# A change to a kernel

A Trainium2 kernel in raw Bass. Each change is traced through the code before it is run; then its result is given, and at the end why.

## The inputs

From the reference program:

~~~python
D_MODEL = 2048
BATCH = 1
SEQ = 256
DEPTH = 1
PLE_DIM = 256
D_MIX = D_MODEL
MLSTM_HEADS = 4
MLSTM_HEAD_DIM = (D_MIX // 2) // MLSTM_HEADS
MLSTM_WIDTH = MLSTM_HEADS * MLSTM_HEAD_DIM
MLSTM_CHUNK = 64
FOX_HEADS = 8
FOX_HEAD_DIM = (D_MIX - MLSTM_WIDTH) // FOX_HEADS
FOX_WIDTH = FOX_HEADS * FOX_HEAD_DIM
FOX_BLOCK = 128
D_FF = ((8 * D_MODEL // 3 + 255) // 256) * 256
CONV_WIDTH = 3
EPS = 1e-6
IN_SIZES = (MLSTM_WIDTH, MLSTM_WIDTH, MLSTM_WIDTH, MLSTM_WIDTH, MLSTM_HEADS, MLSTM_HEADS,
            FOX_WIDTH, FOX_WIDTH, FOX_WIDTH, FOX_HEADS)
IN_TOTAL = sum(IN_SIZES)
CHUNK = 64
LEFT_CHUNKS = 8
BAND = LEFT_CHUNKS + 1
N_HEADS = 16
HEAD_DIM = 64
ATTN_WIDTH = N_HEADS * HEAD_DIM
MAX_REL = 128
POOL_WINDOWS = (2, 4, 8, 16)
N_POOL_GROUPS = len(POOL_WINDOWS)
POOL_WIDTH = D_MODEL // 2
POOL_GROUP = POOL_WIDTH // N_POOL_GROUPS
IN_WIDTH = 3 * ATTN_WIDTH + POOL_WIDTH + 2 * D_MODEL
D_FF_2 = ((8 * D_MODEL + 3 * 256 - 1) // (3 * 256)) * 256
def setup_inputs(seed=0):
    out = dict(first_inputs(seed))
    for name, value in second_inputs(seed + 1).items():
        if name != "x":
            out[name + "_2"] = value
    return out
def setup_inputs(seed=0):
    import zlib
    import numpy as np
    out = dict(_drawn_inputs(seed))
    spreads = {}
    factors = {'mlstm_out_g': 6.953,
     'fox_q_g': 8.0,
     'fox_k_g': 8.0,
     'ffn_norm_g': 3.861,
     'conv_b': 5.473,
     'ple_norm_g': 64.0,
     'norm_mix_2': 7.353,
     'rel_bias_2': 30.205,
     'pool_scale_2': 21.942,
     'norm_ffn_2': 22.087,
     'norm_final_2': 7.413}
    for name, (base, spread) in spreads.items():
        noise = np.random.default_rng([zlib.crc32(name.encode()), seed]).standard_normal(out[name].shape)
        drawn = base * np.exp(spread * noise) if base else spread * noise
        out[name] = __import__('jax').numpy.asarray(drawn.astype(out[name].dtype))
    for name, factor in factors.items():
        out[name] = (out[name] * factor).astype(out[name].dtype)
    return out
~~~

## The kernel

This version passes the check below. Parts that the changes do not touch are left out, as marked.

~~~python
from contextlib import ExitStack
import concourse.bass as bass
from concourse import mybir
F32 = mybir.dt.float32
F32R = mybir.dt.float32r
ALU = mybir.AluOpType
ACT = mybir.ActivationFunctionType
AX = mybir.AxisListType
ds = bass.ds
P = 128
SLOTS = 4
KS = 2
W = 512
NEG = -1.0e30
EPS = 1.0e-6
def sandwich_kernel(nc, A, out, bias_scratch):
    S, D = A["x"].shape[1:]
    T = S // P
    KD = D // P
# ... lines 20 to 24 left out
    FF = A["w_down"].shape[1]
    KF = FF // P
# ... lines 27 to 37 left out
    assert PLE == KS * P and AD == 64 and MAXREL == P and PG == 2 * P and G * PG == D // 2
# ... lines 39 to 52 left out
        v = w_in2[k * P:(k + 1) * P, 0:4 * AW]
        return v.rearrange("p (j b c) -> p b j c", j=4, c=P)[:, ds(b, 1)].rearrange("p o j c -> p (o j) c")
    PHASES = {
        "init": (0, 0, 1, (0, 0, 4, 3)),
# ... lines 57 to 63 stand in the diff
        "rel": (AH // 4, 16, 2, (AH // 2, AH, AH, AH // 2 + G)),
        "mix": (2 * NB, 12, 1, (1, 1, 0, 0)),
        "out2": (NB // 2, 16, 1, (1, 1, 0, 0)),
        "up2": (FF // W, 16, 1, (0, 0, 0, 0)),
        "down2": (NB // 2, KF, 1, (0, 0, 0, 0)),
    }
    STAGE0, PAIR0, LAND0, DMAS = {}, {}, {}, {}
    USE0 = [{}, {}, {}, {}]
    stage = pair = land = 0
    use = [0, 0, 0, 0]
    for name, (pairs, stages, dmas, uses) in PHASES.items():
        STAGE0[name], PAIR0[name], LAND0[name], DMAS[name] = stage, pair, land, dmas
        for b in range(4):
            USE0[b][name] = use[b]
# ... lines 78 to 80 left out
    T1, T2, X1, X2 = range(4)
    class Window:
        def __init__(self, phase, i, first, stages, par, width=W, pair=None):
# ... lines 84 to 90 left out
        def slot(self, j):
            return (self.first + j) % SLOTS
        def stages_to(self, j):
            return self.i * self.per + (self.stage0 + self.first + j + 1)
        def landed(self, j):
            per_turn = 16 * self.dmas
            return self.i * (per_turn * self.per // SLOTS) + (self.land0 + per_turn * ((self.first + j) // SLOTS + 1))
        def end(self):
            return self.stages_to(self.n - 1)
    def pair_windows(phase, i, width=W):
# ... lines 101 to 108 left out
    def proj_windows():
        return [Window("proj", 0, n, 1, n % 2, pair=n // 2) for n in range(NB)]
    RES0 = {"out": NB, "gate": NB + 1, "mix": NB + 2, "out2": NB + 3}
    BLOCKS0 = {"out": 0, "down": NB - 1, "gate": 2 * NB - 1, "mix": 3 * NB - 2, "out2": 4 * NB - 3}
# ... lines 113 to 119 stand in the diff
        def sem(name):
            return ctx.enter_context(nc.semaphore(name))
        sb("gap_before_weights", [P, 480])
        raw = sb("raw", [P, SLOTS, KS, W])
        whi = sb("whi", [P, SLOTS, KS, W], F32R)
        wlo = sb("wlo", [P, SLOTS, KS, W], F32R)
# ... lines 126 to 128 left out
        xt = sb("xt", [P, KD, 2, S], F32R)
        xt_hi, xt_lo = xt[:, :, 0], xt[:, :, 1]
# ... lines 131 to 134 left out
        convs = sb("convs", [P, 4 * KF])
        sumsq = sb("sumsq", [P, 6, T, NB])
        meansq = sb("meansq", [P, 6, T])
        rstd = sb("rstd", [P, 6, T])
# ... lines 139 to 141 left out
        M_MS, M_RS, M_COMB, M_DEN, M_RDEN = (small[:, 2 * n:2 * n + 2] for n in range(5))
# ... lines 143 to 146 left out
        A_MX, A_NMX, A_SUM, A_RINV = (small[:, 28 + 4 * n:32 + 4 * n] for n in range(4))
# ... lines 148 to 153 left out
        def group(tensors, where):
            return [sb(name, shape, dt, where) for name, shape, dt in tensors]
        with ExitStack() as start:
            gain_rows, conv_rows, bias_ext = group([
                ("gain_rows", [P, P], F32), ("conv_rows", [2 * KF, 2, P], F32), ("bias_ext", [AH, EXT], F32)], start)
        with ExitStack() as ple:
            p_s, pt_hi, pt_lo = group([
                ("p_s", [P, T, PLE], F32), ("pt_hi", [P, KS, S], F32R), ("pt_lo", [P, KS, S], F32R)], ple)
        with ExitStack() as rel:
            inv_count, u_sum, btile = group([("inv_count", [P, G, S], F32), ("u_sum", [P, 2, S], F32),
                                             ("btile", [P, 2, 2, 2, P], F32)], rel)
        with ExitStack() as mix:
            sgb, merged, sga = group([
                ("sgb", [P, T, W], F32), ("merged", [P, T, W], F32), ("sga", [P, T, W], F32)], mix)
# ... lines 168 to 175 stand in the diff
                pp, sg_s = group([("pp", [P, T, D], F32), ("sg_s", [P, T, W], F32)], embed)
            mt_hi, mt_lo, s_s, rqk_s, rp_s, rpt_s, dt_s, pw, turned = group([
                ("mt_hi", [P, KD, S], F32R), ("mt_lo", [P, KD, S], F32R),
# ... lines 179 to 181 left out
        (yt_hi, yt_lo, wg_raw, wg_both, bias_bc, gl, lsx, crow, cols, em, rows_bc, mask_m, mask_f,
         qk_s, v_s, so_s, qkt_s, dw_s, pt_s, y_s, f_s, fqk_s, fsq_s, fqt_s, fkt_s, fg_s, fp_s, fpt_s) = group([
# ... lines 184 to 192 left out
            ("f_s", [P, 2, T, 3 * FD], F32), ("fqk_s", [P, T, 2 * FD], F32), ("fsq_s", [P, T, 2 * FD], F32),
            ("fqt_s", [P, S], F32), ("fkt_s", [P, S], F32), ("fg_s", [P, S + P], F32),
            ("fp_s", [P, S + P], F32), ("fpt_s", [P, S + P], F32)], ctx)
# ... lines 196 to 202 stand in the diff
        hi_made = sem("hi_made")
        lo_made = sem("lo_made")
        stage_used = sem("stage_used")
        acc_read = [sem(f"acc_read{par}") for par in range(2)]
        bank_read = [sem(f"bank_read{b}") for b in range(4)]
# ... lines 208 to 212 left out
        rstd_done = sem("rstd_done")
# ... lines 214 to 270 left out
        f_probs = sem("f_probs")
        f_pturned = sem("f_pturned")
        f_out = sem("f_out")
# ... lines 274 to 283 stand in the diff
        conv_step = sem("conv_step")
        hid_act = sem("hid_act")
        hid_hi = sem("hid_hi")
        hid_lo = sem("hid_lo")
# ... lines 288 to 326 left out
        block = ctx.enter_context(nc.Block())
        def reached(eng, semaphore, count):
            if isinstance(count, int) and count <= 0:
                return
            eng.wait_ge(semaphore, count)
        @block.sync
        def _(sp):
# ... lines 334 to 336 left out
            def load(w, view, wait_apart=False, after={}):
                for j in range(w.n):
# ... lines 339 to 342 left out
                    for ks, src in view(j):
                        sp.dma_start(raw[:, s, ks, 0:w.width], src).then_inc(raw_landed[s], 16)
# ... lines 345 to 416 left out
        def _(act):
            def hi(w, after={}):
                for j in range(w.n):
                    s = w.slot(j)
                    act.wait_ge(raw_landed[s], w.landed(j))
                    reached(act, stage_used, w.stages_to(j) - SLOTS)
                    act.activation(whi[:, s, :, 0:w.width], raw[:, s, :, 0:w.width], ACT.Copy).then_inc(hi_made, 1)
                    for piece in after.get(j, []):
                        piece()
# ... lines 426 to 432 left out
            def split(phase, dst, gain):
                r = RES0[phase]
                for kk in range(4):
                    act.wait_ge(res_turned, 2 * r + 1 + kk // 2)
                    k = 4 * (NB - 1) + kk
                    scale = 1.0 if gain is None else gains[:, gain + k:gain + k + 1]
                    act.activation(dst[:, ds(k, 1), :].rearrange("p o c -> p (o c)"), bank[kk // 2][:, (kk % 2) * S:(kk % 2 + 1) * S], ACT.Copy,
                                   scale=scale).then_inc(split_hi, 1)
            def split_blocks(phase, n, dst, gain, home=None):
                act.wait_ge(blocks_turned, n + (BLOCKS0[phase] + 1))
                if gain is None:
                    act.activation(dst[:, ds(4 * n, 4), :], blocks_of[phase][:], ACT.Copy).then_inc(blocks_hi, 1)
# ... lines 445 to 453 left out
            act.activation(gains[:, 0:KD], bank[X1][:, 0:KD], ACT.Copy).then_inc(bank_read[X1], 1)
# ... lines 455 to 457 left out
            def start_half(n, half_):
                act.wait_ge(res_turned, 2 * n + half_ + 1)
                for kk in range(2):
                    k = 4 * n + 2 * half_ + kk
                    act.activation(xt_hi[:, k, :], start_bank[n % 2][half_][:, kk * S:(kk + 1) * S], ACT.Copy,
                                   scale=gains[:, g_mix + k:g_mix + k + 1]).then_inc(split_hi, 1)
# ... lines 464 to 470 left out
            def gate_w_split():
                act.wait_ge(gate_w_landed, 16 * 8)
                act.activation(wg_both[:, :, 0:NG], wg_raw[:], ACT.Copy).then_inc(gate_w_hi, 1)
            def gains_copy():
                act.wait_ge(gains_turned, 1)
                act.activation(gains[:, KD:NGAIN], bank[X1][:, KD:NGAIN], ACT.Copy)
                act.activation(convs[:, :], bank[X1][:, P:P + 4 * KF], ACT.Copy).then_inc(bank_read[X1], 1)
            def logits_exp():
                act.wait_ge(logit_step, 2)
                act.activation(lsx[:, 2], lsx[:, 1], ACT.Exp, scale=-1.0).then_inc(logit_exp, 1)
            def em_exp():
                act.wait_ge(bank_read[X1], USE0[X1]["init"] + 4)
                act.activation(em[:, :, :], cols[:, :, MH:2 * MH], ACT.Exp, scale=-1.0).then_inc(em_made, 1)
            def m_evac_qk(w):
                act.wait_ge(rstd_done, 1)
                act.wait_ge(stage_used, w.end())
                act.activation(qk_s[:, 0, :], acc[0][0][:], ACT.Copy, scale=rstd[:, 0, 0:1]).then_inc(acc_read[0], 1)
            def m_exp(h):
                act.wait_ge(m_decay, h + 1)
                act.activation(dw_s[:, 0:S], dw_s[:, 0:S], ACT.Exp, bias=cols[:, 0, ds(h, 1)]).then_inc(m_weight, 1)
                act.activation(dw_s[:, S:S + P], dw_s[:, S:S + P], ACT.Exp, bias=cols[:, 1, ds(h, 1)]).then_inc(m_weight, 1)
            def m_gate(h, w):
                act.wait_ge(stage_used, w.end())
                for t in range(T):
                    act.activation(so_s[:, t, :], acc[1][t][:, MD:2 * MD], ACT.Sigmoid,
                                   scale=rstd[:, 0, t:t + 1]).then_inc(m_so, 1)
            def m_squares(h):
                act.wait_ge(m_rden, h + 1)
                for t in range(T):
                    reached(act, m_sq, T * h + t)
                    act.activation(sq_out[:, 0:MD], bank[T1 + t][:, 0:MD], ACT.Square,
                                   scale=M_RDEN[:, t:t + 1], accum_out=M_MS[:, t:t + 1]).then_inc(m_sq, 1)
            def m_split(h):
                act.wait_ge(m_yturned, h + 1)
                for d in range(2):
                    act.activation(yt_hi[:, ds(2 * h + d, 1), :].rearrange("p o c -> p (o c)"), bank[T2][:, d * S:(d + 1) * S], ACT.Copy,
                                   scale=gains[:, ds(2 * h + (g_mlstm + d), 1)]).then_inc(m_yhi, 1)
# ... lines 508 to 526 left out
            def f_evac(b, w):
                act.wait_ge(stage_used, w.end())
                act.activation(f_s[:, w.par, 0, :], acc[w.par][0][:, 0:3 * FD], ACT.Copy,
                               scale=rstd[:, 0, 0:1]).then_inc(acc_read[w.par], 1)
            def f_copy_qt(b):
                act.wait_ge(f_turned, b + 1)
                act.activation(fqt_s[:], bank[T1][:, 0:S], ACT.Copy, scale=gains[:, g_fq:g_fq + 1]).then_inc(f_qt, 1)
                act.activation(fkt_s[:], bank[T1][:, S:2 * S], ACT.Copy, scale=gains[:, g_fk:g_fk + 1]).then_inc(bank_read[T1], 1)
# ... lines 535 to 539 left out
            def f_copy_pt(b):
                act.wait_ge(f_pturned, b + 1)
                act.activation(fpt_s[:], bank[T2][:, 0:S + P], ACT.Copy).then_inc(bank_read[T2], 1)
            def f_split(b):
                act.wait_ge(f_out, b + 1)
                act.activation(yt_hi[:, ds(b + MW // P, 1), :].rearrange("p o c -> p (o c)"), bank[X2][:, 0:S], ACT.Copy).then_inc(f_yhi, 1)
# ... lines 546 to 558 left out
            with act.Fori(1, FH // 2) as i:
                _, before = fox_w(i - 1)
                w0, w1 = fox_w(i)
                hi(w0, fox_pieces(2 * i - 1, before, 2 * i - 2))
                hi(w1, fox_pieces(2 * i, w0, 2 * i - 1))
            def residual(phase, n, w, dst, gain):
                after = {3: [lambda: square(phase, n, acc_read[w.par], 2 * w.block + 2)]}
# ... lines 566 to 574 left out
            _, before = fox_w(FH // 2 - 1)
            hi(ws[0], {1: [lambda: f_softmax(FH - 2)], 3: [lambda: f_evac(FH - 1, before), lambda: f_copy_pt(FH - 2)],
                       4: [lambda: f_split(FH - 2), lambda: f_copy_qt(FH - 1)], 6: [lambda: f_softmax(FH - 1)],
                       7: [lambda: f_copy_pt(FH - 1), lambda: f_split(FH - 1)]})
# ... lines 579 to 589 stand in the diff
                act.wait_ge(stage_used, w.end())
                for t in range(T):
# ... lines 592 to 598 stand in the diff
            def glu_evac(i, w):
                norm = NORM["out2"]
                act.wait_ge(rstd_done, norm + 1)
                act.wait_ge(acc_read[1], 2 * w.block)
                act.wait_ge(stage_used, w.end())
                for t in range(T):
                    act.activation(a_s[:, t, :], acc[0][t][:], ACT.Silu, scale=rstd[:, norm, t:t + 1]).then_inc(acc_read[0], 1)
            def glu_split(i):
                act.wait_ge(glu_turned, i + 1)
                act.activation(ht_hi[:, ds(4 * i, 4), :], blocks_of["up2"][:], ACT.Copy).then_inc(glu_hi, 1)
# ... lines 609 to 621 stand in the diff
            with act.Fori(1, FF // W) as i:
                ffn("up", i, ffn_tail("up", i - 1))
            ws = [w for i in range(NB // 2) for w in pair_windows("down", i)]
            hi(ws[0], {**ffn_tail("up", FF // W - 1), 9: [lambda: up_split(FF // W - 1)]})
            def p_split():
                act.wait_ge(p_turned, 1)
                act.activation(pt_hi[:].rearrange("p a b -> p (a b)"), bank[X1][:], ACT.Copy).then_inc(p_hi, 1)
            for n in range(1, NB):
                pieces = residual("down", n - 1, ws[n - 1], xt_hi, g_ple)
                if n == 1:
                    pieces[9] = [p_split]
                hi(ws[n], pieces)
            before = ws[-1]
            for w in proj_windows():
                hi(w)
            def pp_evac(n):
                w = proj_windows()[n]
                act.wait_ge(stage_used, w.end())
                act.activation(pp[:, 0, n * W:(n + 1) * W], acc[w.par][0][:], ACT.Copy).then_inc(acc_read[w.par], 1)
# ... lines 641 to 643 left out
            def gate_sigmoid(n, w):
                act.wait_ge(rstd_done, NORM["down"] + 1)
                act.wait_ge(stage_used, w.end())
                reached(act, res_done, T * n)
                for t in range(T):
                    act.activation(sg_s[:, t, :], acc[w.par][t][:], ACT.Sigmoid,
                                   scale=rstd[:, NORM["down"], t:t + 1]).then_inc(acc_read[w.par], 1)
# ... lines 651 to 664 left out
            def r_evac(b, w):
                act.wait_ge(rstd_done, NORM["gate"] + 1)
                act.wait_ge(stage_used, w.end())
                act.activation(s_s[:, w.par, 0, :], acc[w.par][0][:], ACT.Copy,
                               scale=rstd[:, NORM["gate"], 0:1]).then_inc(acc_read[w.par], 1)
            def r_softmax(b):
                act.wait_ge(r_nmax, b + 1)
                for hh in range(2):
                    act.activation(rp_s[:, hh, 0:P], rp_s[:, hh, 0:P], ACT.Exp, bias=A_NMX[:, 2 * hh:2 * hh + 1],
                                   accum_out=A_SUM[:, 2 * hh:2 * hh + 1]).then_inc(r_exp, 1)
                    act.activation(rp_s[:, hh, P:P + S], rp_s[:, hh, P:P + S], ACT.Exp,
                                   bias=A_NMX[:, 2 * hh + 1:2 * hh + 2],
                                   accum_out=A_SUM[:, 2 * hh + 1:2 * hh + 2]).then_inc(r_exp, 1)
            def r_copy_pt(b):
                act.wait_ge(r_pturned, 2 * b + 1)
                act.activation(rpt_s[:, 0, :], bank[T1][:, 0:S + P], ACT.Copy).then_inc(bank_read[T1], 1)
            def r_split(b):
                act.wait_ge(r_out, b + 1)
                act.activation(xt_hi[:, ds(b, 1), :].rearrange("p o c -> p (o c)"), bank[X1][:, 0:S], ACT.Copy).then_inc(r_yhi, 1)
            def pool_split(g):
                act.wait_ge(y_pool, g + 1)
                for e in range(2):
                    act.activation(xt_hi[:, ds(2 * g + (AW // P + e), 1), :].rearrange("p o c -> p (o c)"), bank[X2][:, e * S:(e + 1) * S],
                                   ACT.Copy, scale=gains[:, ds(2 * g + (g_pool + e), 1)]).then_inc(y_phi, 1)
# ... lines 689 to 704 left out
            def sig(n, w, dst, used):
                act.wait_ge(stage_used, w.end())
                reached(act, *used)
                for t in range(T):
                    act.activation(dst[:, t, :], acc[w.par][t][:], ACT.Sigmoid,
                                   scale=rstd[:, NORM["gate"], t:t + 1]).then_inc(acc_read[w.par], 1)
# ... lines 711 to 732 left out
            act.wait_ge(stage_used, ws[0].stages_to(0))
            act.dma_start(gfin[:], A["norm_final_2"].rearrange("(o c) -> o c", o=1).partition_broadcast(P).rearrange("p o c -> p (o c)")).then_inc(gfin_landed, 16)
# ... lines 735 to 737 left out
            def last_scale(t):
                act.wait_ge(last_rstd, t + 1)
                act.activation(xres[:, t, 0:W], xres[:, t, 0:W], ACT.Copy, scale=rstd[:, norm, t:t + 1]).then_inc(out_left[t], 1)
# ... lines 741 to 743 left out
        def _(dve):
            def lo(w, after={}):
                for j in range(w.n):
                    s = w.slot(j)
                    dve.wait_ge(hi_made, w.stages_to(j))
                    dve.tensor_tensor(wlo[:, s, :, 0:w.width], raw[:, s, :, 0:w.width],
                                      whi[:, s, :, 0:w.width].bitcast(F32), ALU.subtract).then_inc(lo_made, 1)
                    for piece in after.get(j, []):
                        piece()
            def flat(ap):
                return ap.rearrange("p o c -> p (o c)")
            def split(phase, dst_hi, dst_lo, gain):
                r = RES0[phase]
                for kk in range(4):
                    dve.wait_ge(split_hi, 4 * r + 2 * (kk // 2) + 2)
                    k = 4 * (NB - 1) + kk
                    src = bank[kk // 2][:, (kk % 2) * S:(kk % 2 + 1) * S]
                    high = flat(dst_hi[:, ds(k, 1), :]).bitcast(F32)
                    low = flat(dst_lo[:, ds(k, 1), :])
                    scale = 1.0 if gain is None else gains[:, gain + k:gain + k + 1]
# ... lines 764 to 766 left out
            def turn_blocks(src, dst, part, made):
                row = src.rearrange("p t (k b c) -> p t k b c", b=P // B, c=B)[B * part:B * part + B]
                col = dst[:].rearrange("p k (t q r) -> p t k q r", t=T, r=B)
                for b in range(P // B):
                    done = dve.transpose(col[B * b:B * b + B, :, :, part, :], row[:, :, :, b, :])
                if part == P // B - 1:
                    done.then_inc(made, 1)
# ... lines 774 to 792 left out
            def add(n, w):
# ... lines 794 to 898 left out
            def m_mean(h):
                dve.wait_ge(m_sq, T * h + T)
                dve.tensor_scalar(M_MS, M_MS, 1.0 / MD, EPS, ALU.mult, ALU.add).then_inc(m_eps, 1)
# ... lines 902 to 950 left out
            def f_evac(b, w):
                dve.wait_ge(stage_used, w.end())
                dve.tensor_scalar(f_s[:, w.par, 1, :], acc[w.par][1][:, 0:3 * FD], rstd[:, 0, 1:2], None, ALU.mult)\
                    .then_inc(acc_read[w.par], 1)
            def f_meansq(b, w):
                dve.wait_ge(acc_read[w.par], 2 * w.block + 2)
# ... lines 957 to 969 left out
            def f_row_bias(b):
# ... lines 971 to 975 left out
                dve.scalar_tensor_tensor(fg_s[:, P:P + S], row, cols[:, 1, ds(b + 2 * MH, 1)], mask_f[:, P:P + S],
                                         ALU.add, ALU.add).then_inc(f_biased, 1)
            def f_logits(b):
# ... lines 979 to 982 left out
                dve.wait_ge(bank_read[X1], USE0[X1]["fox"] + b + 1)
# ... lines 984 to 993 left out
            def f_split(b):
                dve.wait_ge(f_yhi, b + 1)
                dve.tensor_tensor(flat(yt_lo[:, ds(b + MW // P, 1), :]), bank[X2][:, 0:S],
                                  flat(yt_hi[:, ds(b + MW // P, 1), :]).bitcast(F32), ALU.subtract).then_inc(bank_read[X2], 1)
# ... lines 998 to 1017 left out
            def residual(phase, n, w, dst_hi, dst_lo, gain, final=False):
                after = {3: [lambda: add(n, w)]}
                if n < NB - 1:
                    after.update(turn_parts(phase, n, of_x(n), acc_read[w.par], 2 * w.block + 2))
# ... lines 1022 to 1032 left out
            lo(ws[0], {0: [lambda: f_logits(FH - 2)], 2: [lambda: f_normalise(FH - 2)],
                       3: [lambda: f_evac(FH - 1, before), lambda: f_meansq(FH - 1, before)],
                       4: [lambda: f_scale_qk(FH - 1, before), lambda: f_split(FH - 2)],
                       5: [lambda: f_row_bias(FH - 1)], 6: [lambda: f_logits(FH - 1), lambda: f_normalise(FH - 1)],
                       7: [lambda: f_split(FH - 1)]})
# ... lines 1038 to 1073 stand in the diff
                dve.tensor_tensor(hid[:], a_part, hid[:], ALU.mult).then_inc(hid_made, 1)
            def glu_product(i, a, w):
                dve.wait_ge(acc_read[0], 2 * a.block + 2)
                dve.wait_ge(stage_used, w.end())
                for t in range(T):
                    dve.scalar_tensor_tensor(g_s[:, t, :], acc[1][t][:], rstd[:, NORM["out2"], t:t + 1], a_s[:, t, :],
                                             ALU.mult, ALU.mult).then_inc(acc_read[1], 1)
            def glu_turn(i, q):
                if q == 0:
                    dve.wait_ge(acc_read[1], 2 * (PAIR0["up2"] + i) + 2)
                turn_blocks(g_s[:], blocks_of["up2"], q, glu_turned)
            def glu_split(i):
                dve.wait_ge(glu_hi, i + 1)
                dve.tensor_tensor(ht_lo[:, ds(4 * i, 4), :], blocks_of["up2"][:], ht_hi[:, ds(4 * i, 4), :].bitcast(F32),
                                  ALU.subtract).then_inc(glu_lo, 1)
            def ffn_split(i):
                dve.wait_ge(hid_hi, i + 1)
                dve.tensor_tensor(ht_lo[:, ds(4 * i, 4), :], hid[:], ht_hi[:, ds(4 * i, 4), :].bitcast(F32), ALU.subtract)\
                    .then_inc(hid_lo, 1)
# ... lines 1093 to 1112 stand in the diff
                                  pt_hi[:].rearrange("p a b -> p (a b)").bitcast(F32), ALU.subtract).then_inc(bank_read[X1], 1)
            for n in range(1, NB):
                pieces = residual("down", n - 1, ws[n - 1], xt_hi, xt_lo, g_ple)
                if n == 1:
                    pieces[10] = [p_split]
                lo(ws[n], pieces)
            before = ws[-1]
            for n, w in enumerate(proj_windows()):
                if n == NB - 1:
                    add(NB - 1, before)
                lo(w)
            def pp_evac(n):
                w = proj_windows()[n]
                dve.wait_ge(stage_used, w.end())
                dve.tensor_copy(pp[:, 1, n * W:(n + 1) * W], acc[w.par][1][:]).then_inc(acc_read[w.par], 1)
            def last_turn(q):
                turn_part(q, "last_down", of_x(NB - 1), acc_read[before.par], 2 * before.block + 2)
# ... lines 1130 to 1134 left out
            def gate_add(n, w):
                dve.wait_ge(acc_read[w.par], 2 * w.block + 2)
                dve.wait_ge(acc_read[n % 2], 2 * proj_windows()[n].block + 2)
                for t in range(T):
                    dve.tensor_tensor(sg_s[:, t, :], sg_s[:, t, :], pp[:, t, n * W:(n + 1) * W], ALU.mult).then_inc(gated, 1)
                for t in range(T):
                    dve.wait_ge(gated, T * n + t + 1)
                    x = xres[:, t, n * W:(n + 1) * W]
                    dve.tensor_tensor(x, x, sg_s[:, t, :], ALU.add).then_inc(res_done, 1)
# ... lines 1144 to 1159 left out
            def r_evac(b, w):
                dve.wait_ge(rstd_done, NORM["gate"] + 1)
                dve.wait_ge(stage_used, w.end())
                dve.tensor_scalar(s_s[:, w.par, 1, :], acc[w.par][1][:], rstd[:, NORM["gate"], 1:2], None, ALU.mult)\
                    .then_inc(acc_read[w.par], 1)
            def r_turn(b, w):
                dve.wait_ge(acc_read[w.par], 2 * w.block + 2)
# ... lines 1167 to 1172 left out
            def r_pool(b, par):
# ... lines 1174 to 1177 left out
                dve.wait_ge(bank_read[T2], USE0[T2]["rel"] + 2 * b + 1)
                src = dt_s[:, par, :]
                for n in range(g + 1):
                    shift, dst = 2 ** n, u_sum[:, n % 2, :]
                    dve.tensor_copy(dst[:, 0:shift], src[:, 0:shift])
                    dve.tensor_tensor(dst[:, shift:S], src[:, shift:S], src[:, 0:S - shift], ALU.add).then_inc(u_step, 1)
                    steps += 1
                    dve.wait_ge(u_step, steps)
                    src = dst
                dve.wait_ge(counts_made, 1)
                dve.tensor_tensor(src, src, inv_count[:, g, :], ALU.mult).then_inc(u_step, 1)
                dve.wait_ge(u_step, steps + 1)
                dve.tensor_tensor(dt_s[:, par, :], src, dt_s[:, par, :], ALU.subtract).then_inc(u_step, 1)
            def r_maxima(b, par, use):
                dve.wait_ge(btile_made, b + 1)
                for hh in range(2):
# ... lines 1194 to 1196 left out
                    dve.scalar_tensor_tensor(rp_s[:, hh, P:P + S].rearrange("p (k t) -> p k t", k=2),
                                             bank[X1 + hh][:, P:P + S].rearrange("p (k t) -> p k t", k=2), AD ** -0.5,
                                             btile[:, par, hh, :, ::-1], ALU.mult, ALU.add).then_inc(bank_read[X1 + hh], 1)
                dve.wait_ge(bank_read[X1], USE0[X1]["rel"] + 2 * b + 1)
                dve.wait_ge(bank_read[X2], USE0[X2]["rel"] + use + 1)
# ... lines 1202 to 1219 left out
            def r_split(b):
                dve.wait_ge(r_yhi, b + 1)
                dve.tensor_tensor(flat(xt_lo[:, ds(b, 1), :]), bank[X1][:, 0:S],
                                  flat(xt_hi[:, ds(b, 1), :]).bitcast(F32), ALU.subtract).then_inc(bank_read[X1], 1)
            def pool_split(g):
# ... lines 1225 to 1230 left out
                done.then_inc(bank_read[X2], 1)
# ... lines 1232 to 1248 left out
            def mix_a(n, w, ga):
                dve.wait_ge(acc_read[0], 2 * ga.block + 2)
# ... lines 1251 to 1332 left out
        def _(pe):
            def free(b, phase, n):
                reached(pe, bank_read[b], USE0[b][phase] + n)
            def multiply(w, high, low, k0=0, before={}, after={}, within={}):
                reached(pe, acc_read[w.par], 2 * w.block)
                for j in range(w.n):
                    for piece in before.get(j, []):
                        piece()
                    s = w.slot(j)
                    pe.wait_ge(lo_made, w.stages_to(j))
                    for kk in range(KS):
                        k = k0 + KS * j + kk
                        for t in range(T):
                            out_ = acc[w.par][t][:, 0:w.width]
                            h_, l_ = high[:, k, t * P:(t + 1) * P], low[:, k, t * P:(t + 1) * P]
                            wh_, wl_ = whi[:, s, kk, 0:w.width], wlo[:, s, kk, 0:w.width]
                            pe.matmul(out_, h_, wh_, start=(j == 0 and kk == 0), stop=False)
                            pe.matmul(out_, h_, wl_, start=False, stop=False)
                            done = pe.matmul(out_, l_, wh_, start=False, stop=(j == w.n - 1 and kk == KS - 1))
                        if kk == 0:
                            for piece in within.get(j, []):
                                piece()
                    done.then_inc(stage_used, 1)
                    for piece in after.get(j, []):
                        piece()
# ... lines 1358 to 1445 left out
            def m_numerator(h):
                pe.wait_ge(bank_read[X1], USE0[X1]["mlstm"] + h + 1)
# ... lines 1448 to 1455 left out
            def m_out_turn(h):
                pe.wait_ge(bank_read[T1], USE0[T1]["mlstm"] + h + 1)
# ... lines 1458 to 1489 left out
            def f_scores(b):
                pe.wait_ge(bank_read[T1], USE0[T1]["fox"] + b + 1)
# ... lines 1492 to 1500 left out
            def f_output(b, par):
                pe.wait_ge(bank_read[T2], USE0[T2]["fox"] + b + 1)
# ... lines 1503 to 1513 left out
            multiply(w0, xt_hi, xt_lo, after={3: [lambda: m_numerator(MH - 1)]})
            pieces = fox_pieces(0, 0)
            pieces[0] = [lambda: m_out_turn(MH - 1)]
            multiply(w1, xt_hi, xt_lo, after=pieces)
            with pe.Fori(1, FH // 2) as i:
                w0, w1 = fox_w(i)
                multiply(w0, xt_hi, xt_lo, after=fox_pieces(2 * i - 1, 1, 2 * i - 2))
                multiply(w1, xt_hi, xt_lo, after=fox_pieces(2 * i, 0, 2 * i - 1))
            def residual(phase, w):
                return {2: [lambda: turn(of_x(NB - 1), phase, acc_read[w.par], 2 * w.block + 2)]}
            ws = [w for i in range(NB // 2) for w in pair_windows("out", i)]
            multiply(ws[0], yt_hi, yt_lo,
                     before={6: [lambda: pe.wait_ge(bank_read[X2], USE0[X2]["fox"] + FH - 1)],
                             7: [lambda: pe.wait_ge(bank_read[X2], USE0[X2]["fox"] + FH)]},
                     after={1: [lambda: f_weights_turn(FH - 2)],
                            2: [lambda: f_output(FH - 2, 0), lambda: f_turn(FH - 1)], 3: [lambda: f_scores(FH - 1)],
                            5: [lambda: f_weights_turn(FH - 1)]},
# ... lines 1531 to 1574 stand in the diff
                    ffn(up, i, {}, {})
                ws = [w for i in range(NB // 2) for w in pair_windows(down, i)]
                if up == "up":
                    multiply(ws[0], ht_hi, ht_lo, before={KF // KS - 2: [lambda: pe.wait_ge(hid_lo, FF // W)]})
                else:
                    multiply(ws[0], ht_hi, ht_lo, before={0: [lambda: pe.wait_ge(glu_lo, FF // W - 1)],
                                                          KF // KS - 2: [lambda: pe.wait_ge(glu_lo, FF // W)]})
                for n in range(1, NB):
                    after = extra if n == 1 else {}
                    if down == "down2" and n == NB - 1:
                        multiply_last(ws[n], ht_hi, ht_lo)
                    else:
                        multiply(ws[n], ht_hi, ht_lo, after=after)
            def products(out_, w, high, low, j, t, start, stop, cols_=slice(0, W)):
                s = w.slot(j)
                for kk in range(KS):
                    k = KS * j + kk
# ... lines 1592 to 1596 left out
            def multiply_last(w, high, low):
                reached(pe, acc_read[w.par], 2 * w.block)
                for j in range(w.n - SLOTS):
                    pe.wait_ge(lo_made, w.stages_to(j))
                    for t in range(T):
                        done = products(acc[w.par][t][:], w, high, low, j, t, j == 0, False)
                    done.then_inc(stage_used, 1)
                for j in range(w.n - SLOTS, w.n):
                    pe.wait_ge(lo_made, w.stages_to(j))
                    done = products(acc[w.par][0][:], w, high, low, j, 0, False, j == w.n - 1)
                done.then_inc(first_ended, 1)
                for c in range(2):
                    cols_ = slice(c * (W // 2), (c + 1) * (W // 2))
                    for j in range(w.n - SLOTS, w.n):
                        out_ = acc[w.par][1][:, cols_] if c == 0 else bank[X1][:, 0:W // 2]
                        done = products(out_, w, high, low, j, 1, c == 1 and j == w.n - SLOTS, j == w.n - 1, cols_)
                        if c == 1:
                            done.then_inc(stage_used, 1)
# ... lines 1615 to 1624 left out
            pe.wait_ge(bank_read[X1], USE0[X1]["down"] + 1)
# ... lines 1626 to 1631 left out
            def u_turn(b, w):
                pe.wait_ge(acc_read[w.par], 2 * w.block + 2)
# ... lines 1634 to 1653 left out
            def r_output(b, par):
                pe.wait_ge(bank_read[T1], USE0[T1]["rel"] + b + 1)
                pe.wait_ge(bank_read[T2], USE0[T2]["rel"] + 2 * b + 2)
# ... lines 1657 to 1696 left out
            def mixers_split():
                pe.wait_ge(bank_read[X1], USE0[X1]["rel"] + 2 * last + 2)
                pe.wait_ge(bank_read[X2], USE0[X2]["rel"] + 3 * G)
# ... lines 1700 to 1710 left out
        def _(pool):
# ... lines 1712 to 1727 left out
            def norm(n):
                pool.wait_ge(meansq_done, n + 1)
                pool.tensor_scalar(meansq[:, n, :], meansq[:, n, :], 1.0 / D, EPS, ALU.mult, ALU.add).then_inc(meansq_eps, 1)
                pool.wait_ge(meansq_eps, n + 1)
                pool.tensor_tensor(rstd[:, n, :], meansq[:, n, :], half[:, 0:T], ALU.pow).then_inc(rstd_done, 1)
# ... lines 1733 to 1739 left out
            pool.dma_start(bias_bc[:, 0:2 * MH], A["mlstm_gate_bias"].partition_broadcast(P).rearrange("p o c -> p (o c)")).then_inc(bias_landed, 16)
            pool.dma_start(bias_bc[:, 2 * MH:NG], A["fox_f_bias"].partition_broadcast(P).rearrange("p o c -> p (o c)")).then_inc(bias_landed, 16)
            for tap in range(3):
                pool.dma_start(conv_rows[KF * (tap % 2):KF * (tap % 2 + 1), tap // 2, :],
                               A["conv_w"][0][tap:tap + 1, :].rearrange("o (k p) -> (o k) p", p=P)).then_inc(convs_landed, 16)
            pool.dma_start(conv_rows[KF:2 * KF, 1, :], A["conv_b"].rearrange("o (k p) -> (o k) p", p=P)).then_inc(convs_landed, 16)
# ... lines 1746 to 1748 left out
            pool.tensor_copy(bias_ext[:, RB:EXT], bias_ext[:, RB - 1:RB].to_broadcast([AH, EXT - RB])).then_inc(ext_made, 1)
# ... lines 1750 to 1756 left out
            for c0, n, landed in ((0, MH, m_rows_landed), (MH, FH, f_rows_landed)):
                src = row_scratch[c0:c0 + n, :].rearrange("(o r) c -> o r c", o=1).partition_broadcast(P)
                pool.dma_start(rows_bc[:, c0:c0 + n, :], src.rearrange("p o r c -> p (o r) c")).then_inc(landed, 16)
# ... lines 1760 to 1764 left out
            def f_rstd(b):
                pool.wait_ge(f_ss, b + 1)
                pool.tensor_tensor(F_RS, F_SS, half[:], ALU.pow).then_inc(f_rs, 1)
# ... lines 1768 to 1779 stand in the diff
            pool.wait_ge(stage_used, proj_windows()[-1].end())
            for g, window in enumerate(POOL_WINDOWS):
                pool.memset(inv_count[:, g, window - 1:S], 1.0 / window)
# ... lines 1783 to 1788 left out
            def btiles(b, par):
                for kind, src in ((0, off), (1, diagonal)):
                    pool.dma_start(btile[:, par, :, kind, :], src[:, ds(2 * b, 2), :]).then_inc(btile_landed, 16)
# ... lines 1792 to 1809 left out
            pool.tensor_scalar(meansq[:, n, :], meansq[:, n, :], 1.0 / D, EPS, ALU.mult, ALU.add).then_inc(early_mean, 1)
            pool.wait_ge(early_mean, 1)
            def last_power(t, part):
                pool.wait_ge(last_squared, part + 1)
                pool.tensor_tensor(rstd[:, n, t:t + 1], LAST_SQ[:, part:part + 1], half[:, 0:1], ALU.pow).then_inc(last_rstd, 1)
# ... lines 1815 to 1838 left out
~~~

## The check

Each version is built for the chip and then run in the instruction-level simulator with its race detector on. The run must end, and the outputs must be finite and agree with the reference within bounds. A version can fail by a data race, a semaphore race, a deadlock, NaN or inf, wrong values, a read of memory that it has not written, or a refusal by the build. The simulator fills memory that was never written with NaN and refuses most reads of bytes that still belong to an earlier tile. The race detector takes semaphore waits and drains, with what follows from them, as order. Queue order serves between TensorE's matmuls and transposes, except in the row-tile case below; on another engine it does not order a compute instruction's write after an earlier compute instruction's read, whatever the distance. It also counts as data races, when nothing orders them, two engines on one PSUM bank and 32-partition quadrant, reads included; two matmuls from different row tiles of one tiling mode into one bank and quadrant; and two Pool instructions in which different Q7 cores both read or both write the same 16 partitions, the cores being counted from each operand's start partition. A wait on an engine's compute instruction covers its earlier compute instructions. Most reads of SBUF or PSUM bytes last written under another tensor's name are refused, padding included.

## Change 1, to the kernel above

~~~diff
--- before.py
+++ after.py
@@ -57,7 +57,7 @@
         "mlstm": (MH, 16, 2, (MH, 2 * MH, MH, 0)),
         "fox": (FH // 2, 16, 2, (FH, FH, FH, FH)),
         "out": (NB // 2, 16, 1, (1, 1, 0, 0)),
-        "up": (FF // W, 16, 1, (0, 0, FF // W, FF // W)),
+        "up": (FF // W, 16, 1, (0, 0, 0, 0)),
         "down": (NB // 2, KF, 1, (0, 0, 1, 0)),
         "proj": (NB // 2, 2, 1, (0, 0, 0, 0)),
         "gate": (NB // 2, 16, 1, (1, 1, 0, 0)),
@@ -113,7 +113,6 @@
     B = 32
     NORM = {"init": 0, "out": 1, "down": 2, "gate": 3, "out2": 4, "down2": 5}
     row_scratch = nc.dram_tensor("row_scratch", (MH + FH, S), F32).ap()
-    rstd_scratch = nc.dram_tensor("rstd_scratch", (S,), F32).ap()
     with ExitStack() as ctx:
         def sb(name, shape, dt=F32, where=ctx):
             return where.enter_context(nc.sbuf_tensor(name, shape, dt))
@@ -168,8 +167,7 @@
         a_s, g_s, hid = group([("a_s", [P, T, W], F32), ("g_s", [P, T, W], F32), ("hid", [P, 4, S], F32)], ctx)
         sb("gap_before_stationary", [P, 80])
         with ExitStack() as hidden:
-            ht_hi, ht_lo, rstd_row = group([("ht_hi", [P, KF, S], F32R), ("ht_lo", [P, KF, S], F32R),
-                                            ("rstd_row", [P, 1, S], F32)], hidden)
+            ht_hi, ht_lo = group([("ht_hi", [P, KF, S], F32R), ("ht_lo", [P, KF, S], F32R)], hidden)
         with ExitStack() as second:
             zt_hi, zt_lo = group([("zt_hi", [P, KD, S], F32R), ("zt_lo", [P, KD, S], F32R)], second)
             with ExitStack() as embed:
@@ -196,7 +194,6 @@
         acc = [[ctx.enter_context(nc.psum_tensor(f"acc{par}{t}", [P, W], F32)) for t in range(T)] for par in range(2)]
         bank = [ctx.enter_context(nc.psum_tensor(name, [P, W], F32)) for name in ("T1", "T2", "X1", "X2")]
         start_bank = [bank[0:2], acc[1]]
-        a_bank = [acc[0][0], acc[0][1], bank[X1], bank[X2]]
         blocks_of = {"out": hid, "down": hid, "last_down": turned, "gate": turned, "mix": turned, "out2": turned, "up2": hid}
         a_part = a_s[:].rearrange("p t (h c) -> p (t h) c", h=2)
         raw_landed = [sem(f"raw_landed{s}") for s in range(SLOTS)]
@@ -274,10 +271,8 @@
         f_yhi = sem("f_yhi")
         glu_turned = sem("glu_turned")
         glu_lo = sem("glu_lo")
-        rstd_stored = sem("rstd_stored")
-        rstd_row_landed = sem("rstd_row_landed")
-        a_low = sem("a_low")
-        a_scaled = sem("a_scaled")
+        a_turned = sem("a_turned")
+        first_tap = sem("first_tap")
         g_turned = sem("g_turned")
         conv_done = sem("conv_done")
         hid_made = sem("hid_made")
@@ -579,11 +574,19 @@
             for n in range(1, NB):
                 hi(ws[n], residual("out", n - 1, ws[n - 1], xt_hi, g_ffn))
             before = ws[-1]
-            def up_low(i, w):
+            def up_evac_a(i, w):
+                act.wait_ge(rstd_done, NORM["out"] + 1)
                 reached(act, hid_made, i)
                 act.wait_ge(stage_used, w.end())
-                for c in range(4):
-                    act.activation(a_part[:, c, :], a_bank[c][:, S:2 * S], ACT.Copy).then_inc(a_low, 1)
+                for t in range(T):
+                    act.activation(a_s[:, t, :], acc[0][t][:], ACT.Copy, scale=rstd[:, NORM["out"], t:t + 1]).then_inc(acc_read[0], 1)
+            def up_first_tap(i):
+                act.wait_ge(a_turned, i + 1)
+                for kk in range(4):
+                    k = 4 * i + kk
+                    done = act.activation(a_part[:, kk, :], hid[:, kk, :], ACT.Identity, bias=convs[:, ds(k + KF * 3, 1)],
+                                          scale=convs[:, ds(k + KF * 2, 1)])
+                done.then_inc(first_tap, 1)
             def up_evac_g(i, w):
                 act.wait_ge(rstd_done, NORM["out"] + 1)
                 reached(act, hid_made, i)
@@ -592,7 +595,7 @@
                     act.activation(g_s[:, t, :], acc[1][t][:], ACT.Copy, scale=rstd[:, NORM["out"], t:t + 1]).then_inc(acc_read[1], 1)
             def up_gelu(i):
                 act.wait_ge(conv_done, i + 1)
-                act.activation(hid[:], hid[:], ACT.Gelu).then_inc(hid_act, 1)
+                act.activation(a_part, a_part, ACT.Gelu).then_inc(hid_act, 1)
             def up_split(i):
                 act.wait_ge(hid_made, i + 1)
                 act.activation(ht_hi[:, ds(4 * i, 4), :], hid[:], ACT.Copy).then_inc(hid_hi, 1)
@@ -609,13 +612,13 @@
             def ffn_tail(phase, i):
                 if phase == "up":
                     _, g = pair_windows(phase, i)
-                    return {1: [lambda: up_gelu(i)], 3: [lambda: up_evac_g(i, g)]}
+                    return {2: [lambda: up_gelu(i)], 3: [lambda: up_evac_g(i, g)]}
                 return {8: [lambda: glu_split(i)]}
             def ffn(phase, i, pieces, first=False):
                 a, g = pair_windows(phase, i)
                 hi(a, pieces)
                 if phase == "up":
-                    hi(g, {1: [] if first else [lambda: up_split(i - 1)], 3: [lambda: up_low(i, a)]})
+                    hi(g, {1: [] if first else [lambda: up_split(i - 1)], 3: [lambda: up_evac_a(i, a)], 7: [lambda: up_first_tap(i)]})
                 else:
                     hi(g, {1: [] if first else [lambda: glu_split(i - 1)], 3: [lambda: glu_evac(i, a)]})
             ffn("up", 0, residual("out", NB - 1, before, xt_hi, g_ffn), True)
@@ -1038,36 +1041,27 @@
             for n in range(1, NB):
                 lo(ws[n], residual("out", n - 1, ws[n - 1], xt_hi, xt_lo, g_ffn))
             before = ws[-1]
-            a_freed = [acc_read[0], acc_read[0], bank_read[X1], bank_read[X2]]
-            def up_a(i, a):
-                for c in range(4):
-                    dve.wait_ge(a_low, 4 * i + c + 1)
-                    dve.tensor_tensor(a_part[:, c, :], a_bank[c][:, 0:S], a_part[:, c, :], ALU.add).then_inc(a_freed[c], 1)
-                dve.wait_ge(acc_read[0], 2 * a.block + 2)
-                dve.wait_ge(bank_read[X2], USE0[X2]["up"] + i + 1)
-                dve.wait_ge(rstd_row_landed, 16)
-                dve.tensor_tensor(a_part, a_part, rstd_row[:].to_broadcast([P, 4, S]), ALU.mult).then_inc(a_scaled, 1)
-            def up_turn(g, part):
+            def up_turn_a(i, a, part):
                 if part == 0:
+                    reached(dve, hid_lo, i)
+                    dve.wait_ge(acc_read[0], 2 * a.block + 2)
+                turn_blocks(a_s[:], hid, part, a_turned)
+            def up_turn(i, g, part):
+                if part == 0:
+                    dve.wait_ge(conv_done, i + 1)
                     dve.wait_ge(acc_read[1], 2 * g.block + 2)
-                turn_blocks(g_s[:], a_part, part, g_turned)
+                turn_blocks(g_s[:], hid, part, g_turned)
             def conv(i, tap):
-                if tap == 2:
-                    reached(dve, hid_hi, i)
-                    dve.wait_ge(a_scaled, i + 1)
+                if tap == 1:
+                    dve.wait_ge(first_tap, i + 1)
                 else:
-                    dve.wait_ge(conv_step, 2 * i + 2 - tap)
+                    dve.wait_ge(conv_step, i + 1)
+                shift = 2 - tap
                 for kk in range(4):
-                    src = a_part[:, kk, :]
-                    k = 4 * i + kk
-                    taps = convs[:, ds(k + KF * tap, 1)]
-                    if tap == 2:
-                        done = dve.tensor_scalar(hid[:, kk, :], src, taps, convs[:, ds(k + KF * 3, 1)], ALU.mult, ALU.add)
-                    else:
-                        shift = 2 - tap
-                        done = dve.scalar_tensor_tensor(hid[:, kk, shift:S], src[:, 0:S - shift], taps, hid[:, kk, shift:S],
-                                                        ALU.mult, ALU.add)
-                done.then_inc(conv_done if tap == 0 else conv_step, 1)
+                    done = dve.scalar_tensor_tensor(a_part[:, kk, shift:S], hid[:, kk, 0:S - shift],
+                                                    convs[:, ds(4 * i + kk + KF * tap, 1)], a_part[:, kk, shift:S],
+                                                    ALU.mult, ALU.add)
+                done.then_inc(conv_step if tap == 1 else conv_done, 1)
             def up_product(i):
                 dve.wait_ge(hid_act, i + 1)
                 dve.wait_ge(g_turned, i + 1)
@@ -1093,20 +1087,23 @@
             def ffn_tail(phase, i, last=False):
                 a, w = pair_windows(phase, i)
                 if phase == "up":
-                    return {**{3 + q: [lambda q=q: up_turn(w, q)] for q in range(P // B)}, 7: [lambda: up_product(i)]}
+                    return {0: [lambda: conv(i, 1)], 1: [lambda: conv(i, 0)],
+                            **{4 + q: [lambda q=q: up_turn(i, w, q)] for q in range(P // B)}}
                 after = {3: [lambda: glu_product(i, a, w)], **{4 + q: [lambda q=q: glu_turn(i, q)] for q in range(P // B)}}
                 return {**after, 9: [lambda: glu_split(i)]} if last else after
             def ffn(phase, i, pieces, first=False):
                 a, g = pair_windows(phase, i)
                 lo(a, pieces)
-                lo(g, {1: [] if first else [lambda: ffn_split(i - 1)],
-                       4: [lambda: up_a(i, a)], 5: [lambda: conv(i, 2)], 6: [lambda: conv(i, 1)], 7: [lambda: conv(i, 0)]}
-                   if phase == "up" else {} if first else {2: [lambda: glu_split(i - 1)]})
+                if phase == "up":
+                    products = {} if first else {0: [lambda: up_product(i - 1)], 2: [lambda: ffn_split(i - 1)]}
+                    lo(g, {**products, **{4 + q: [lambda q=q: up_turn_a(i, a, q)] for q in range(P // B)}})
+                else:
+                    lo(g, {} if first else {2: [lambda: glu_split(i - 1)]})
             ffn("up", 0, residual("out", NB - 1, before, xt_hi, xt_lo, g_ffn, True), True)
             with dve.Fori(1, FF // W) as i:
                 ffn("up", i, ffn_tail("up", i - 1))
             ws = [w for i in range(NB // 2) for w in pair_windows("down", i)]
-            lo(ws[0], {**ffn_tail("up", FF // W - 1), 9: [lambda: ffn_split(FF // W - 1)]})
+            lo(ws[0], {**ffn_tail("up", FF // W - 1), 8: [lambda: up_product(FF // W - 1)], 10: [lambda: ffn_split(FF // W - 1)]})
             def p_split():
                 dve.wait_ge(p_hi, 1)
                 dve.tensor_tensor(pt_lo[:].rearrange("p a b -> p (a b)"), bank[X1][:],
@@ -1531,44 +1528,10 @@
                      within={6: [lambda: f_output(FH - 1, 1)]})
             for n in range(1, NB):
                 multiply(ws[n], yt_hi, yt_lo)
-            def multiply_turned(w, blocks, before={}, after={}):
-                reached(pe, acc_read[w.par], 2 * w.block)
-                for j in range(w.n):
-                    for piece in before.get(j, []):
-                        piece()
-                    s = w.slot(j)
-                    pe.wait_ge(lo_made, w.stages_to(j))
-                    def both_halves():
-                        for kk in range(KS):
-                            for c in range(4):
-                                done = pe.matmul(blocks[c][:], whi[:, s, kk, c * P:(c + 1) * P], xt[:, KS * j + kk].rearrange("p h c -> p (h c)"),
-                                                 start=(j == 0 and kk == 0), stop=(j == w.n - 1 and kk == KS - 1))
-                        return done
-                    def high_half():
-                        for kk in range(KS):
-                            for c in range(4):
-                                done = pe.matmul(blocks[c][:, 0:S], wlo[:, s, kk, c * P:(c + 1) * P], xt_hi[:, KS * j + kk, :],
-                                                 start=False, stop=False)
-                        return done
-                    if j % 2 == 0:
-                        both_halves()
-                        done = high_half()
-                    else:
-                        high_half()
-                        done = both_halves()
-                    done.then_inc(stage_used, 1)
-                    for piece in after.get(j, []):
-                        piece()
             def ffn(phase, i, before, after):
                 a, g = pair_windows(phase, i)
-                if phase == "up":
-                    free(X1, "up", i)
-                    free(X2, "up", i)
-                    multiply_turned(a, a_bank, before=before, after=after)
-                    multiply(g, xt_hi, xt_lo)
-                else:
-                    multiply(a, xt_hi, xt_lo, before=before, after=after)
-                    multiply(g, xt_hi, xt_lo)
+                multiply(a, xt_hi, xt_lo, before=before, after=after)
+                multiply(g, xt_hi, xt_lo)
             def hidden_then_down(up, down, before, w_last, extra={}):
                 ffn(up, 0, splits_ready(before), residual(before, w_last))
                 with pe.Fori(1, FF // W) as i:
@@ -1768,12 +1731,6 @@
             with pool.Fori(0, FH) as b:
                 f_rstd(b)
             norm(NORM["out"])
-            pool.wait_ge(rstd_done, NORM["out"] + 1)
-            pool.dma_start(rstd_scratch.rearrange("(t p) -> p t", p=P), rstd[:, NORM["out"], :],
-                           allow_slow_non_contiguous=True).then_inc(rstd_stored, 16)
-            pool.wait_ge(rstd_stored, 16)
-            pool.dma_start(rstd_row[:, 0, :], rstd_scratch.rearrange("(o s) -> o s", o=1).partition_broadcast(P).rearrange("p o s -> p (o s)"))\
-                .then_inc(rstd_row_landed, 16)
             pool.wait_ge(hid_lo, FF // W)
             pool.dma_start(p_s[:], A["p"][0, 0].rearrange("(t p) c -> p t c", p=P)).then_inc(p_landed, 16)
             norm(NORM["down"])
~~~

### Trace

1. Hunks, in order:
 - `PHASES["up"]`: X1 and X2 uses go from 11 each to 0, which shifts later `USE0` values.
 - `rstd_scratch` (DRAM) goes; `rstd_row` (1 KiB per partition) goes from `hidden`.
 - `a_bank` goes.
 - Semaphores `rstd_stored`, `rstd_row_landed`, `a_low`, `a_scaled` go; `a_turned`, `first_tap` come.
 - ACT: `up_low` becomes `up_evac_a` (acc[0] to `a_s`); `up_first_tap` is new (`hid` to `a_part`); Gelu moves from `hid` to `a_part`; pieces move.
 - DVE: `up_a` goes; `up_turn_a` is new (`a_s` to `hid`); `up_turn` now writes `hid`; `conv` does two taps; pieces move.
 - PE: `multiply_turned` goes; the a window uses `multiply`.
 - Pool: the two rstd DMAs and a wait go.

2. Sizes. FF = 5632, KF = 44, FF//W = 11, T = 2, NB = 4. A window of "up" has 16/2 = 8 stages, j = 0..7; "down" has KF/KS = 22. New piece keys are 0 to 7 in "up" and 8, 9, 10 in `ws[0]` of "down", so each is reached. Space only shrinks, and `rstd_row` was the last member of `hidden`, so `ht_hi` and `ht_lo` keep their place in the group.

3. Bank accounting. The removed `up_a` gave `bank_read[X1]` and `bank_read[X2]` 11 increments each; the removed `free(X1, "up", i)` and `free(X2, "up", i)` go with them. The table entry becomes 0, and `USE0` is summed from it. The printed later wait `USE0[X1]["down"] + 1` therefore falls by 11 in step with the increments. For `acc_read[0]`, the old code incremented it for c = 0 and 1; the new code does so for t = 0 and 1. Both give 2 per block, matching `2 * w.block`.

4. PE. `multiply(a, ...)` writes acc[0][0] and acc[0][1] with `start` only at j = 0, kk = 0. The banks are separate, so each start flag clears only its own group. It waits `acc_read[0], 2 * w.block`, so block i follows the evacuation of block i-1. ACT reads acc[0] only after `stage_used, w.end()`, while PE is in acc[1]. Bank conflict between ACT and PE? Different banks; closed. Orientation: out = x.T-block against weights gives token partitions and 512 features, which is what the g window already gives.

5. `a_s` layout. `turn_blocks(a_s[:], hid, part, a_turned)`: row is [32, t, k, c] for one b, col is [32, t, k, r] for one q = part. Feature 128k + 32b + c lands on partition 32b + c of block k; token 128t + 32q + r lands in that column. `hid[:, kk, :]` is then feature block 4i + kk over 256 tokens. The same call already fills `hid` from `g_s` in up2. `a_turned` is incremented once, on part 3's last transpose, so i + 1 is the right count.

6. Scale and convolution. `up_evac_a` applies rstd per token, a partition there, so the row broadcast is not needed. First tap: bias at column k + 3*KF, scale at k + 2*KF, the very columns the old tap 2 used. `Identity` with pointer scale and bias: the Trainium skill's ScalarE page gives func(scale*in + bias) with [128,1] pointer operands, and names identity as a filler of every table set. Taps 1 and 0 use shifts 1 and 2 with columns k + KF and k, and read the unmodified `hid`, so a[s], a[s-1], a[s-2] all enter. The in-place `a_part` input and output have identical ranges. `convs` was written on ACT by `gains_copy`; is ACT's own read ordered? That write increments `bank_read[X1]`, and the printed `em_exp` on ACT waits for `USE0[X1]["init"] + 4`, the full count of the init phase; closed.

7. Accesses of `hid` in trip i:
 - `up_turn_a` writes after `hid_lo >= i`. That covers DVE's `ffn_split(i-1)`, which itself waited `hid_hi >= i`, so ACT's `up_split` is covered too.
 - `up_first_tap` reads after `a_turned >= i+1`.
 - `conv(i,1)` waits `first_tap >= i+1`; `conv(i,0)` waits `conv_step >= i+1`, which only tap 1 now increments, once per trip.
 - `up_turn` overwrites `hid` with g. Is queue order all that separates it from the taps' reads? No: `dve.wait_ge(conv_done, i + 1)` covers tap 0 and the earlier tap 1, and the latter covers ACT's read.
 - `up_product` waits `g_turned` and `hid_act`, then `hid_made`.
 
 For i = 0, `reached(dve, hid_lo, 0)` emits nothing, yet `hid` was read by the "out" block splits. The wait `acc_read[0], 2*a.block + 2` needs ACT's evacuation, hence PE's a window, which consumes those split blocks (the exact PE wait is in lines left out, unchanged in the diff). The ordering follows from data that the matmuls need.

8. Accesses of `a_s`. `up_evac_a(i)` waits `hid_made >= i`, after the product of i-1 read `a_part`. DVE turns read after `acc_read[0]` reaches both increments. First tap overwrites after `a_turned`. Taps follow `first_tap`, Gelu follows `conv_done`, the product follows `hid_act`. Every hand-over has a wait. `g_s`: `up_evac_g(i)` waits `hid_made >= i`; DVE's product of i-1 comes after its turn of `g_s`, and a wait covers earlier instructions, so the turn's reads are finished.

9. Deadlock, middle trip i = 5, stages 0..7 (a), 8..15 (g), four slots:
 - ACT after hi15 of trip 4 waits `a_turned = 5`; DVE gives it after lo15, needing only hi15. Closed.
 - DVE after lo0: `conv(4,1)` waits `first_tap = 5`, already issued. After lo1: `conv(4,0)`. ACT after hi2: Gelu waits `conv_done = 5`, which needs hi1 at most.
 - ACT after hi3: `up_evac_g(4)` needs trip 4's stage 15 used; its lo is before. `hid_made >= 4` came in trip 4 after lo8.
 - DVE after lo4: `up_turn` waits `acc_read[1]`, given after hi3. Ends after lo7.
 - DVE after lo8: product(4). ACT after hi9: `up_split(4)` waits `hid_made = 5`. DVE after lo10: `ffn_split`, `hid_hi = 5` issued after hi9.
 - ACT after hi11: `up_evac_a(5)` needs stages 0..7 used, whose lo pieces wait on nothing later. hi12 needs stage 8 used; PE there needs `acc_read[1]`, given after hi3.
 - DVE after lo12: `up_turn_a` waits that evacuation, issued before hi12.
 
 No cycle.

10. First and last trips. At i = 0 `up_evac_a` waits `rstd_done >= 2` after hi11. The final residual pieces ride on window a on ACT and DVE, before any g stage; Pool's `norm(NORM["out"])` stands before the `hid_lo` wait. The old DVE piece after stage 12 needed the same result, though the line that makes meansq is left out. For i = 10 the tail runs in `ws[0]` of "down": conv at 0 and 1, Gelu at 2, evac at 3, turns 4 to 7, product at 8, `up_split` at 9, `ffn_split` at 10. PE waits `hid_lo >= 11` before stage 20. DVE's stage 10 does not depend on stage 20; closed.

11. Removed blocks. The `rstd_row_landed`, `a_scaled` and `a_low` waits leave with their increments. `conv`'s former wait on `hid_hi` is replaced by the stronger `hid_lo`. Pool's two DMAs had no other printed reader.

12. Weighing. No printed line shows an unordered access, a count mismatch or a cycle. The riskiest new access is `up_turn` overwriting `hid` while taps may still read it, closed by `dve.wait_ge(conv_done, i + 1)`. The remainder of risk lies in lines left out that might name a removed object, and in the first trip's hand-over of `hid`. The forecast is that the version passes.

Verdict before the run: it passes the check (chance of passing: 87 in 100).

### Result

The version passed the check. It also gave the right result on a Trainium2 chip.

## Why change 1 passed

A near version failed with a data race:

~~~text
RaceCondition: Single-core race (core 0)
WRITE(hid) without proper synchronization with prior op READ(hid) which is DVE instruction #670, but this WRITE is only synchronized with DVE instructions through #667.
Prior Instruction I-6009 : DVE TensorTensor out=[dt.float32r@ht_lo_set:R[DVE_tmp_6016][[11264, 128], [1, 1024]]] in=[dt.float32@hid_set:[[1024, 128], [1, 1024]], dt.float32@ht_hi_set:R[DVE_tmp_6014][[11264, 128], [1, 1024]]] op=AluOpType.subtract  update:S[hid_lo]++1
Current Instruction I-6033 : DVE StreamTranspose wait:S[acc_read0]>=R[DVE_tmp_6030] out=[dt.float32@hid_set:[[1024, 32], [128, 2], [256, 4], [1, 32]]] in=[dt.float32@a_s_set:[[1024, 32], [128, 8], [1, 32]]] 
~~~

From that version to this one:

~~~diff
--- before.py
+++ after.py
@@ -1042,10 +1042,12 @@
                 lo(ws[n], residual("out", n - 1, ws[n - 1], xt_hi, xt_lo, g_ffn))
             before = ws[-1]
-            def up_turn_a(a, part):
+            def up_turn_a(i, a, part):
                 if part == 0:
+                    reached(dve, hid_lo, i)
                     dve.wait_ge(acc_read[0], 2 * a.block + 2)
                 turn_blocks(a_s[:], hid, part, a_turned)
-            def up_turn(g, part):
+            def up_turn(i, g, part):
                 if part == 0:
+                    dve.wait_ge(conv_done, i + 1)
                     dve.wait_ge(acc_read[1], 2 * g.block + 2)
                 turn_blocks(g_s[:], hid, part, g_turned)
@@ -1087,5 +1089,5 @@
                 if phase == "up":
                     return {0: [lambda: conv(i, 1)], 1: [lambda: conv(i, 0)],
-                            **{4 + q: [lambda q=q: up_turn(w, q)] for q in range(P // B)}}
+                            **{4 + q: [lambda q=q: up_turn(i, w, q)] for q in range(P // B)}}
                 after = {3: [lambda: glu_product(i, a, w)], **{4 + q: [lambda q=q: glu_turn(i, q)] for q in range(P // B)}}
                 return {**after, 9: [lambda: glu_split(i)]} if last else after
@@ -1095,5 +1097,5 @@
                 if phase == "up":
                     products = {} if first else {0: [lambda: up_product(i - 1)], 2: [lambda: ffn_split(i - 1)]}
-                    lo(g, {**products, **{4 + q: [lambda q=q: up_turn_a(a, q)] for q in range(P // B)}})
+                    lo(g, {**products, **{4 + q: [lambda q=q: up_turn_a(i, a, q)] for q in range(P // B)}})
                 else:
                     lo(g, {} if first else {2: [lambda: glu_split(i - 1)]})
~~~

The tightest place is `hid` changing hands on DVE. In a middle trip `ffn_split(i - 1)` reads `hid` after stage 10, and `up_turn_a(i, a, 0)` overwrites it after stage 12. `reached(dve, hid_lo, i)` orders them: only `ffn_split` gives `hid_lo`.

The near version lacked that wait. Its message fits: the prior read is the subtract into `ht_lo` that updates `hid_lo`, #670; the current write is a StreamTranspose from `a_s` to `hid`, waiting on `acc_read0` alone and synchronized with DVE only through #667. That wait cannot stand in: `up_evac_a` waits for `hid_made` and for stages up to the a window's end, all ahead of `ffn_split`. The deciding rule is the check's: on DVE, queue order does not order a write after an earlier read.

Before the change, `conv` tap 2 waited for `a_scaled`, whose increment followed `ffn_split` on DVE, and so covered its read.

The other added wait, `conv_done`, guards `up_turn` against tap 0. That pair also looks ordered through ACT: `up_gelu` waits for `conv_done` before `up_evac_g` increments `acc_read[1]`. Removing only that wait was not run.

The trace in hindsight. The forecast was right. Step 7 decided it: it paired `up_turn_a` with `ffn_split(i-1)` and closed the pair by `hid_lo >= i`, the very pair the near version's message names. Step 1 miscounts one hunk: two Pool waits go, on `rstd_done` and on `rstd_stored`, not one; nothing later rests on the count. Step 12 named `up_turn` over the taps as riskiest; the run points to `up_turn_a` instead, and the taps also have an order through `up_gelu` and `up_evac_g`. Step 7's first trip rests on a PE wait that is left out, and step 10's on the left-out line that makes `meansq`. The pass settles the doubts about both hand-overs, left-out users of the removed names and deadlock for the check; the chip's right result was reported separately.

To carry over. When a change makes DVE refill a buffer that an earlier DVE instruction reads, find a wait whose increment comes at or after that read; a wait for the new source data, such as `acc_read[0]` here, may be met by increments that precede it.
